# A change to a kernel

A Trainium2 kernel in raw Bass. Each change is traced through the code before it is run; then its result is given, and at the end why.

## The inputs

From the reference program:

~~~python
D_MODEL = 2048
BATCH = 1
SEQ = 256
DEPTH = 1
LRU_WIDTH = D_MODEL
LRU_BLOCKS = 16
LRU_BLOCK_DIM = LRU_WIDTH // LRU_BLOCKS
LRU_C = 8.0
CONV_WIDTH = 4
CONV_LEFT = 2
N_HEADS = 16
N_KV_HEADS = 4
HEAD_DIM = 128
GROUP = N_HEADS // N_KV_HEADS
ATTN_WIDTH = N_HEADS * HEAD_DIM
KV_WIDTH = N_KV_HEADS * HEAD_DIM
WINDOW = 128
BLOCK = 128
ROPE_THETA = 500000.0
ROT_DIM = HEAD_DIM // 4
NORM_EPS = 1e-6
IN_SPLITS = (LRU_WIDTH, LRU_WIDTH, ATTN_WIDTH, KV_WIDTH, KV_WIDTH, ATTN_WIDTH, D_MODEL, D_MODEL)
IN_WIDTH = sum(IN_SPLITS)
DEPTH_2 = 2
MIX_WIDTH = D_MODEL
A_HEAD_DIM = 64
A_WIDTH = 3 * D_MODEL // 8
A_Q_HEADS = A_WIDTH // A_HEAD_DIM
A_KV_HEADS = A_Q_HEADS // 3
A_GROUP = A_Q_HEADS // A_KV_HEADS
A_KV_WIDTH = A_KV_HEADS * A_HEAD_DIM
ATTN_BLOCK = 128
ROT_DIM_2 = A_HEAD_DIM // 4
B_WIDTH = D_MODEL // 4
B_CONV_WIDTH = 31
C_HEAD_DIM = 128
C_HEADS = (MIX_WIDTH - A_WIDTH - B_WIDTH) // C_HEAD_DIM
C_WIDTH = C_HEADS * C_HEAD_DIM
C_CONV_WIDTH = 4
CHUNK = 64
def setup_inputs(seed=0):
    out = dict(first_inputs(seed))
    for name, value in second_inputs(seed + 1).items():
        if name != "x":
            out[name + "_2"] = value
    return out
def setup_inputs(seed=0):
    import zlib
    import numpy as np
    out = dict(_drawn_inputs(seed))
    spreads = {}
    factors = {'lru_b_r': 8.0,
     'lru_b_i': 8.0,
     'attn_sink': 8.0,
     'norm_post_w': 3.465,
     'norm_w_2': 4.269,
     'q_norm_w_2': 8.0,
     'k_norm_w_2': 8.0,
     'sinks_2': 5.041,
     'b_conv_b_2': 7.038,
     'b_ln_w_2': 8.0,
     'b_ln_b_2': 8.0,
     'b_pw_b_2': 8.0,
     'c_onorm_w_2': 7.333}
    for name, (base, spread) in spreads.items():
        noise = np.random.default_rng([zlib.crc32(name.encode()), seed]).standard_normal(out[name].shape)
        drawn = base * np.exp(spread * noise) if base else spread * noise
        out[name] = __import__('jax').numpy.asarray(drawn.astype(out[name].dtype))
    for name, factor in factors.items():
        out[name] = (out[name] * factor).astype(out[name].dtype)
    return out
~~~

## The kernel

This version passes the check below. Parts that the changes do not touch are left out, as marked.

~~~python
import math
from collections import namedtuple
from contextlib import ExitStack, contextmanager
import numpy as np
import concourse.bass as bass
from concourse import mybir
F32 = mybir.dt.float32
F32R = mybir.dt.float32r
I32 = mybir.dt.int32
ACT = mybir.ActivationFunctionType
ALU = mybir.AluOpType
AX_X = mybir.AxisListType.X
P = 128
D = 2048
T = 256
KT = D // P
SLOT_COLS = 2048
SBUF_END = 229344
HALF_K = KT // 2
# ... lines 20 to 25 stand in the diff
ROPE_THETA = 500000.0
LRU_PASSES = KT // 2
KV_HEADS_1, HEAD_DIM_1, ROT_1 = 4, 128, 32
LAYERS = 2
HEAD_DIM_2, HEADS_2, ROT_2 = 64, 12, 16
B_TILES = 4
TAPS_B = 31
# ... lines 33 to 44 left out
def constant_columns():
    cols, parts, at = {}, [], 0
    def put(name, a):
        nonlocal at
        a = np.asarray(a, np.float32).reshape(P, -1)
        cols[name] = (at, a.shape[1])
# ... lines 51 to 87 left out
    return cols, np.concatenate(parts, 1)
# ... lines 89 to 93 left out
def phase(nc, name, sems, late=(), closing=None):
    with ExitStack() as stack:
        def sbuf(n, shape, dt=F32):
            return stack.enter_context(nc.sbuf_tensor(f"{name}_{n}", shape, dt))
        named = {n: stack.enter_context(nc.semaphore(f"{name}_{n}")) for n in sems.split()}
        s = record(**named, sbuf=sbuf, all=[sem for n, sem in named.items() if n not in late])
        yield s
        with nc.Block() as block:
            @block.sync
            def _(sp):
# ... lines 104 to 108 left out
            def _(pool):
# ... lines 110 to 112 left out
            def _(act):
# ... lines 114 to 116 left out
            def _(dve):
# ... lines 118 to 120 left out
            def _(pe):
                for sem in s.all[4::5]:
                    pe.sem_clear(sem)
def constant(k, name, p=P):
# ... lines 125 to 141 left out
def chain(engine, sem, since=0):
# ... lines 143 to 158 left out
        here = at[0]
# ... lines 160 to 167 left out
def round_chunk(act, k, s, since, c):
    act.wait_ge(s.xscaled, since.xscaled + c + 1)
    act.activation(k.xn_hi[:, chunk(c)], k.x_whole[:, chunk(c)], ACT.Copy).then_inc(s.chunked, 1)
def split_chunk(dve, k, s, since, c):
    dve.wait_ge(s.chunked, since.chunked + c + 1)
    dve.tensor_tensor(k.xn_lo[:, chunk(c)], k.x_whole[:, chunk(c)], k.xn_hi[:, chunk(c)].bitcast(F32), ALU.subtract).then_inc(s.normed, 1)
def spread_root(pe, k, s, since, split):
    pe.wait_ge(s.rooted, since.rooted + 2)
    pe.wait_ge(s.xsplit, since.xsplit + split)
# ... lines 177 to 179 left out
class Ring:
    def __init__(self, k, s, first, ready, last):
        self.k, self.s, self.first, self.ready, self.last = k, s, first, ready, last
# ... lines 183 to 187 left out
    def load(self, sp, n):
# ... lines 189 to 192 left out
        sp.dma_start(self.k.w_raw[:, self.place(n)], self.k.w[self.first + n]).then_inc(self.loaded[self.place(n)], 16)
    def round(self, act, n):
        if n < self.ready or n >= self.last:
            return
        act.wait_ge(self.loaded[self.place(n)], 16 * ((self.first + n) // SLOTS + 1))
        act.activation(self.k.w_hi[:, self.place(n)], self.k.w_raw[:, self.place(n)], ACT.Copy).then_inc(self.s.rounded, 1)
    def residual(self, dve, n):
# ... lines 200 to 203 left out
        dve.tensor_tensor(self.k.w_lo[:, at], self.k.w_raw[:, at], self.k.w_hi[:, at].bitcast(F32), ALU.subtract)\
           .then_inc(self.s.split, 1)
    def residual_part(self, dve, n, part):
# ... lines 207 to 209 left out
        here = slice(512 * part, 512 * part + 512)
# ... lines 211 to 213 left out
        if part == 3:
            ins.then_inc(self.s.split, 1)
    def await_slot(self, pe, n):
        pe.wait_ge(self.s.split, self.count(n))
# ... lines 218 to 280 left out
def first_parts(k, t, s):
    nc = k.nc
    z, aux = k.z, k.aux
    put, goto = k.put, k.goto
    ring = Ring(k, s, 0, 0, SLOTS_1 + AHEAD)
# ... lines 286 to 290 left out
    padded = put("padded", [P, 2, T + 4])
# ... lines 292 to 296 left out
    S = [put(f"S{p}", [P, 2, 2, T]) for p in range(2)]
# ... lines 298 to 339 left out
    x_in = (s.x0, s.x1, s.x2, s.x3)
# ... lines 341 to 352 left out
    def sync(sp):
        for h in range(2):
            for m in range(2):
                sp.dma_start(x_first[:, m, half(m, h)], t["x"][:, m, half(m, h)]).then_inc(x_in[2 * m + h], 16)
        for q in range(4):
            sp.dma_start(k.w_raw[:, 0, Q * q:Q * q + Q], k.w[0][:, Q * q:Q * q + Q]).then_inc(quarter[q], 16)
# ... lines 359 to 369 left out
        sp.dma_start(k.norm_w[:], t["p2"][0, :, P2_NORM:P2_NORM + KT]).then_inc(s.w2_in, 16)
# ... lines 371 to 391 left out
        sp.wait_ge(s.w2_in, 16)
# ... lines 393 to 401 left out
    def scalar(act):
        act.wait_ge(s.eps, 1)
        act.activation(k.warm[:], k.eps[:], ACT.Sqrt)
        for h in range(2):
            for m in range(2):
                act.wait_ge(x_in[2 * m + h], 16)
# ... lines 408 to 410 left out
        act.wait_ge(s.averaged, 1)
        act.activation(k.root[:], k.mean[:], ACT.Sqrt, bias=k.eps[:]).then_inc(s.rooted, 1)
        def round_quarter(q):
            act.wait_ge(quarter[q], 16)
            here = slice(Q * q, Q * q + Q)
            act.activation(k.w_hi[:, 0, here], k.w_raw[:, 0, here], ACT.Copy).then_inc(s.first_rounded if q < 3 else s.rounded, 1)
        def scale_second(c):
            act.wait_ge(s.rooted, 2)
            here = slice(Q * c, Q * c + Q)
            act.activation(x_first[:, 1, here], x_first[:, 1, here], ACT.Copy, scale=k.root[:, 1:2]).then_inc(s.ascaled, 1)
        def round_x(c):
            for j in range(4 * c, 4 * c + 4):
                act.wait_ge(s.turned, j + 1)
                act.activation(k.xn_hi[:, j], aux[j % 4][:, 0:T], ACT.Copy, scale=col(P1_NORM, j)).then_inc(s.xrounded, 1)
# ... lines 425 to 433 left out
        for q in range(4):
            here = slice(Q * q, Q * q + Q)
            act.activation(k.w_hi[:, 1, here], k.w_raw[:, 1, here], ACT.Copy).then_inc(s.second_rounded if q < 3 else s.rounded, 1)
# ... lines 437 to 470 left out
        def input_copy(i, b):
# ... lines 472 to 474 left out
            else:
                act.wait_ge(s.cleared, 1)
            act.activation(padded[:, b, 2:2 + T], tile(b), ACT.Copy).then_inc(s.ucopied, 1)
        def round_y(i):
            act.wait_ge(s.dsteps, 8 * i + 8)
            act.activation(k.y_hi[:, 2 * i:2 * i + 2], y[:], ACT.Copy).then_inc(s.rounded_y, 1)
        for i in range(LRU_PASSES + 1):
# ... lines 482 to 498 left out
            if i == 2:
                act.wait_ge(s.rchain, RCHAIN_1 + 8)
                act.activation(sin_1[:, :, 0:16], rest_1[:, :, 0:16], ACT.Sin, scale=-1.0).then_inc(s.rlooked, 1)
# ... lines 502 to 509 left out
        for m in range(2):
            act.activation(q_tok[:, m], z[m][:, 0:Q], ACT.Copy).then_inc(s.kcopied, 1)
        ring.round(act, SLOT_V + 3)
        ring.round(act, SLOT_V + 4)
        for h in range(2):
            act.wait_ge(s.kturned, h + 1)
            act.activation(keys[:, 2 * h:2 * h + 2], both(aux[2 + h]), ACT.Copy).then_inc(s.keyed, 1)
# ... lines 517 to 527 left out
        def copy_weights(c, p):
            act.wait_ge(flipped[p], c + 1)
            for h in range(2):
                act.activation(S[p][:, h], both(aux[2 * p + h]), ACT.Copy).then_inc(fcopied[p], 1)
        def round_yb(c, p):
            act.wait_ge(yout[p], c + 1)
            act.activation(yb_hi[:, 4 * c + 2 * p:4 * c + 2 * p + 2], y_now[p][:], ACT.Copy).then_inc(yrounded[p], 1)
# ... lines 535 to 554 left out
        for c in range(4):
            n = SLOT_ATT + 8 * c
            if c == 0:
                act.wait_ge(s.used, SLOT_V + 4)
                for m in range(2):
                    act.activation(values[:, m], z[2 + m][:, 0:Q], ACT.Copy).then_inc(s.vcopied, 1)
            finish_chunk(c - 1, n)
            act.wait_ge(s.used, n + 4)
            for m in range(2):
                act.activation(q_tok[:, m], z[m][:, 0:Q], ACT.Copy).then_inc(s.qcopied, 1)
            ring.round(act, n + 7)
            for h in range(2):
                act.wait_ge(s.qturned, 2 * c + h + 1)
                act.activation(q_turned[:, 2 * h:2 * h + 2], both(aux[2 + h]), ACT.Copy).then_inc(s.qevac, 1)
# ... lines 569 to 576 left out
        def sigmoids(out, first, c, sem):
            act.wait_ge(s.used, first + 4 * c + 4)
# ... lines 579 to 592 left out
        def round_merged(c):
            for j in range(4 * c, 4 * c + 4):
                act.wait_ge(s.mturned, j + 1)
                act.activation(k.xn_hi[:, j], aux[j % 4][:, 0:T], ACT.Copy).then_inc(s.mrounded, 1)
# ... lines 597 to 608 left out
        def squares_out(c):
# ... lines 610 to 612 left out
            for m in range(2):
# ... lines 614 to 617 left out
                act.activation(junk[:, m, 0:Q], pair(c)[m], ACT.Square, scale=D ** -0.5, accum_out=oss[:, m, c:c + 1]).then_inc(s.osq, 1)
# ... lines 619 to 631 left out
        act.activation(k.post_root[:], oss_sum[:], ACT.Sqrt, bias=k.eps[:]).then_inc(s.orstd, 1)
    def vector(dve):
        dve.memset(padded[:], 0.0).then_inc(s.cleared, 1)
        dve.wait_ge(s.squared, 4)
        dve.tensor_reduce(k.mean[:], k.squares[:, :, 0:2], AX_X, ALU.add).then_inc(s.averaged, 1)
# ... lines 637 to 642 left out
        def split_quarter(q):
# ... lines 644 to 648 left out
            dve.tensor_tensor(k.w_lo[:, 0, here], k.w_raw[:, 0, here], k.w_hi[:, 0, here].bitcast(F32), ALU.subtract)\
               .then_inc(s.first_split if q < 3 else s.split, 1)
        def split_x(c):
            for j in range(4 * c, 4 * c + 4):
                dve.wait_ge(s.xrounded, j + 1)
                dve.scalar_tensor_tensor(out=k.xn_lo[:, j], in0=aux[j % 4][:, 0:T], scalar=col(P1_NORM, j),
                                         in1=k.xn_hi[:, j].bitcast(F32), op0=ALU.mult, op1=ALU.subtract).then_inc(s.xsplit, 1)
# ... lines 656 to 667 left out
        for q in range(4):
# ... lines 669 to 673 left out
            dve.tensor_tensor(k.w_lo[:, 1, here], k.w_raw[:, 1, here], k.w_hi[:, 1, here].bitcast(F32), ALU.subtract)\
               .then_inc(s.second_split if q < 3 else s.split, 1)
# ... lines 676 to 714 left out
        def split_y(i):
            dve.wait_ge(s.rounded_y, i + 1)
            dve.tensor_tensor(k.y_lo[:, 2 * i:2 * i + 2], y[:], k.y_hi[:, 2 * i:2 * i + 2].bitcast(F32),
                              ALU.subtract).then_inc(s.ydone, 1)
# ... lines 719 to 806 left out
        def split_yb(c, p):
            dve.wait_ge(yrounded[p], c + 1)
            at = 4 * c + 2 * p
            dve.tensor_tensor(yb_lo[:, at:at + 2], y_now[p][:], yb_hi[:, at:at + 2].bitcast(F32), ALU.subtract)\
# ... lines 811 to 864 left out
        def split_merged(c):
            for j in range(4 * c, 4 * c + 4):
                dve.wait_ge(s.mrounded, j + 1)
                dve.tensor_tensor(k.xn_lo[:, j], aux[j % 4][:, 0:T], k.xn_hi[:, j].bitcast(F32), ALU.subtract)\
                   .then_inc(s.msplit, 1)
        for c in range(4):
# ... lines 871 to 879 left out
                flink = chain(dve, s.fchain)
                dve.wait_ge(s.fin, 32)
                flink(lambda: dve.tensor_copy(angle_2[:], pos_2[:]))
                flink(lambda: dve.tensor_scalar(angle_2[:], angle_2[:], f_2[:, 0:1], None, ALU.mult))
# ... lines 884 to 893 stand in the diff
                gate_b(3)
            elif c == 1:
                dve.wait_ge(s.post_in, 16)
            if c:
                weigh(c - 1)
            ring.residual(dve, n + 3)
            ring.residual(dve, n + 4)
            if c == 0:
# ... lines 902 to 913 stand in the diff
            if j % 4 == 0:
                pe.wait_ge(s.scaled, min(2 * c + 2, 3 + c))
            if j % 4 == 0 and c >= 2:
                pe.wait_ge(s.ascaled, c - 1)
# ... lines 918 to 922 left out
        def first_rows(kk):
            if kk == 12:
                pe.wait_ge(s.split, 1)
            elif kk % 4 == 0:
                pe.wait_ge(s.first_split, kk // 4 + 1)
            pe.wait_ge(s.xsplit, kk + 1)
# ... lines 929 to 941 left out
        def second_rows(kk):
            if kk == 12:
                pe.wait_ge(s.split, 2)
# ... lines 945 to 1082 left out
        for c in range(4):
            if c < 2:
                pe.wait_ge(s.pb, 2 * (c + 3))
            else:
                pe.wait_ge(s.ow, 2 * (c - 1))
# ... lines 1088 to 1096 left out
    k.x_in, k.weighed = x_t, merged
    return record(sync=sync, scalar=scalar, vector=vector, tensor=tensor, gpsimd=gpsimd)
LAYER_SEMS = (
    "loaded0 loaded1 loaded2 loaded3 loaded4 rounded split used "
    "p2_in narrow_in tables_in "
    "joined turned xsplit squared_x averaged rooted spread rowed whole xscaled chunked normed gscaled "
    "cleared gsig opened taps "
# ... lines 1104 to 1112 left out
    "ux0 ux1 ucopied0 ucopied1 xturned0 xturned1 xx0 xx1 uu0 uu1 ucopy0 ucopy1 ww0 ww1 wt0 wt1 "
    "ws vnew kv so sstate ocopied osq orstd on oturned osteps ygated orounded olo "
    "xin added out_half stored weight_in")
FIRST_COUNTS = {
    "rounded": 155, "split": 155, "used": 152, "p1_in": 16, "ident_in": 16,
    "consts_in": 32, "x0": 16, "x1": 16, "x2": 16, "x3": 16, "eps": 1, "squared": 4, "averaged": 1, "rooted": 2,
    "first0": 16, "first1": 16, "first2": 16, "first_rounded": 3, "first_split": 3, "second_rounded": 3,
    "second_split": 3, "scaled": 6, "ascaled": 2, "turned": 16, "xrounded": 16, "xsplit": 16, "weights0": 64,
    "weights1": 64, "gated": 16, "cleared": 1, "chain": 26, "exped": 1, "ucopied": 16, "conv": 64, "gsig": 16,
# ... lines 1122 to 1127 left out
    "msplit": 16, "fin": 32, "fchain": 18, "flooked": 2, "xt_in": 16, "post_in": 16, "w2_in": 16, "out_half": 1,
    "osq": 8, "ow": 8, "osum": 1, "orstd": 1, "oroot": 1,
}
LAYER_COUNTS = {
    "p2_in": 16, "tables_in": 144,
    "narrow_in": 32, "xin": 16, "weight_in": 16, "whole": 28, "rounded": 68, "squared_x": 2, "rooted": 2, "gsig": 4,
    "chunked": 4, "kcopied": 2, "emptied": 44, "krstd": 2, "qcopied": 6, "rstd": 6, "rounded12": 1, "zcopied": 6, "negexp": 1,
# ... lines 1135 to 1141 stand in the diff
    "amat0": 1, "intra0": 1, "xdone0": 6, "kscaled1": 2, "vscaled1": 2, "ucopied0": 5, "amat1": 1, "intra1": 1, "xdone1": 6,
    "ucopied1": 5, "wt0": 2, "sstate": 14, "ocopied": 4, "vnew": 3, "wt1": 2, "on": 4, "osteps": 8, "ygated": 3, "olo": 3,
    "added": 8, "turned": 28, "used": 68, "spread": 1, "kturned": 2, "qturned": 6, "bg": 1, "rows_in": 16, "scored0": 3,
    "sums": 1, "flipped0": 3, "scored1": 3, "mixed0": 3, "flipped1": 3, "summed": 6, "mixed1": 3, "bsummed": 1, "bsquares": 1,
    "rows": 3, "bmixed": 4, "kflipped0": 1, "vflipped0": 1, "kk0": 1, "qk0": 1, "kflipped1": 1, "aturned0": 1, "vflipped1": 1,
    "ux0": 5, "kk1": 1, "xx0": 5, "qk1": 1, "xturned0": 4, "aturned1": 1, "ux1": 5, "xx1": 5, "xturned1": 4, "uu0": 1,
    "ww0": 1, "kv": 3, "so": 4, "ws": 3, "uu1": 1, "ww1": 1, "oturned": 4, "out_half": 1, "cleared": 2, "prepared": 4,
    "ylo": 6, "weighted": 6, "bylo": 4, "stored": 0,
}
def shared_names():
    first, layer = B1_SEMS.split(), LAYER_SEMS.split()
    spare = [n for n in first if n not in layer]
    fresh = [n for n in layer if n not in first]
    own = fresh[:SEMAPHORES - len(first)]
    taken = dict(zip(fresh[len(own):], spare))
    return own, {n: taken[n] if n in taken else n for n in layer}
# ... lines 1158 to 1179 left out
def layer_parts(k, t, s, layer):
    nc = k.nc
    z, aux = k.z, k.aux
    more = layer + 1 < LAYERS
    H, G, B = C_HEADS, C_HEADS // 2, B_TILES
    PAD = TAPS_C - 1
    M = 13
    own, place = shared_names()
    since = record(**{n: FIRST_COUNTS.get(place[n], 0) + layer * count for n, count in LAYER_COUNTS.items()})
    ring = Ring(k, s, SLOTS_1 + layer * SLOTS_2, AHEAD, SLOTS_2 + (AHEAD if more else 0))
    goto = k.goto
    def put(name, shape, dt=F32):
        return k.put(f"{name}_{layer}", shape, dt)
# ... lines 1193 to 1214 left out
    assert goto(units_at) <= second_at, "first units"
# ... lines 1216 to 1237 left out
    S = [put(f"S{p}", [P, 2, 3 * P]) for p in range(2)]
# ... lines 1239 to 1244 left out
    before, not_before = put("before", [P, CHUNK]), put("not_before", [P, CHUNK])
# ... lines 1246 to 1257 left out
    padded = put("padded", [P, 3, PAD + T])
# ... lines 1259 to 1281 left out
    uu, ucopy, ww, wt = (s.uu0, s.uu1), (s.ucopy0, s.ucopy1), (s.ww0, s.ww1), (s.wt0, s.wt1)
    uu_since, ucopy_since, ww_since, wt_since = (since.uu0, since.uu1), (since.ucopy0, since.ucopy1), (since.ww0, since.ww1), (since.wt0, since.wt1)
# ... lines 1284 to 1295 left out
    def pair(c):
        return (z[2 - 2 * (c % 2)][:, 0:Q], z[3 - 2 * (c % 2)][:, 0:Q])
# ... lines 1298 to 1313 left out
    def part_of(hf):
        return slice(CHUNK * hf, CHUNK * hf + CHUNK)
    def at_half(r, hf):
        return slice(P * r + CHUNK * hf, P * r + CHUNK * hf + CHUNK)
# ... lines 1318 to 1320 left out
        return 2 * h + 2 * (h // 2)
    def states(c):
        return 2 + 6 * c
    def halves_of_heads():
# ... lines 1325 to 1330 stand in the diff
        return slice(Q * c, Q * c + Q)
    def kv_of(u, h):
        return (2 * u + h) // 3
    x_in = k.x_in
    first_c = 3 if layer else 0
    kept_before = 2 * 16 + layer * 8 * 16
    wholes = KT - 4 * first_c
    k.x_in = x_t
    def sync(sp):
        ring.load(sp, 3)
# ... lines 1341 to 1349 stand in the diff
        sp.dma_start(sink_row[:], t["sinks_2"][layer:layer + 1].to_broadcast([P, HEADS_2])).then_inc(s.tables_in, 16)
        ring.load(sp, 6)
        sp.dma_start(mask[:], constant(k, "window_2")).then_inc(s.tables_in, 16)
        sp.dma_start(cumulate[:], constant(k, "cumulate")).then_inc(s.tables_in, 16)
# ... lines 1354 to 1359 left out
        sp.dma_start(pw[:].rearrange("p a n -> p (a n)"), k.pw[layer]).then_inc(s.tables_in, 16)
        there, arrived = (t["state"], k.kept) if more else (t["out"], s.stored)
        for n in range(8, SLOTS_2 + AHEAD):
            ring.load(sp, n)
            if n == 12:
                sp.wait_ge(s.used, since.used + 8)
                sp.dma_start(turn[:], constant(k, "turn_2")).then_inc(s.narrow_in, 16)
                sp.dma_start(v_rest[:].rearrange("p k n -> p (k n)"), k.v_rest[layer]).then_inc(s.narrow_in, 16)
                sp.dma_start(rows[:].rearrange("p a n -> p (a n)"), k.rows_c[layer:layer + 1].to_broadcast([P, 2 * H]))\
# ... lines 1369 to 1374 left out
            if n == SLOT_OUT2 + 4 and more:
                sp.dma_start(k.norm_w[:], t["p2"][layer + 1, :, P2_NORM:P2_NORM + KT]).then_inc(s.weight_in, 16)
            if n in (SLOT_OUT2 + 11, SLOT_OUT2 + 13, SLOT_OUT2 + 17):
                c = (SLOT_OUT2 + 11, SLOT_OUT2 + 13, SLOT_OUT2 + 17).index(n)
                for m in range(2):
                    sp.wait_ge(s.added, since.added + 2 * c + m + 1)
                    sp.dma_start(there[:, m, cols(c)], x_t[:, m, cols(c)]).then_inc(arrived, 16)
        for m in range(2):
            sp.wait_ge(s.added, since.added + 7 + m)
            sp.dma_start(there[:, m, cols(3)], x_t[:, m, cols(3)]).then_inc(arrived, 16)
        if more:
            sp.wait_ge(s.weight_in, since.weight_in + 16)
    def scalar(act):
        if layer == 0:
            act.wait_ge(k.first.w2_in, 16)
# ... lines 1390 to 1411 stand in the diff
        for n in range(1, SLOT_KV):
            ring.round(act, n + 3)
            if n % 2 == 0:
                gate_in(n // 2 - 1)
# ... lines 1416 to 1420 left out
        def key_in(b):
# ... lines 1422 to 1424 left out
            act.activation(q_raw[1][:, b], tile(2 + b), ACT.Copy, scale=col(P2_KN)).then_inc(s.kcopied, 1)
            act.activation(q_sq[:, b], tile(2 + b), ACT.Square).then_inc(s.emptied, 1)
        def root(bank, out, sem, before):
            act.activation(out, both(bank), ACT.Ln, bias=k.eps[:], scale=1.0 / HEAD_DIM_2).then_inc(sem, 1)
            act.wait_ge(sem, before + 1)
            act.activation(out, out, ACT.Exp, scale=-0.5).then_inc(sem, 1)
# ... lines 1431 to 1434 left out
        act.activation(v_rest_hi[:], v_rest[:], ACT.Copy).then_inc(s.rounded12, 1)
# ... lines 1436 to 1441 left out
        for b in range(2):
            act.activation(z12[:, b, 0::2], z[b][:, T:V_COLS:2], ACT.Copy).then_inc(s.zcopied, 1)
            for hf in range(2):
                act.activation(z12[part_of(1 - hf), b, 1::2], z[b][part_of(hf), T + 1:V_COLS:2], ACT.Copy).then_inc(s.zcopied, 1)
            act.activation(values[:, b], tile(b), ACT.Copy).then_inc(s.emptied, 1)
        def query_in(j):
# ... lines 1448 to 1455 left out
            act.activation(q_raw[i % 2][:, j % 2], tile(bank_of(SLOT_Q + j)), ACT.Copy, scale=col(P2_QN)).then_inc(s.qcopied, 1)
# ... lines 1457 to 1483 left out
        def exps(u):
            p, c = u % 2, u // 2
            act.wait_ge(soft[p], soft_since[p] + M * c + 6)
            for h in range(2):
                for b in range(2):
                    i = 2 * h + b
                    there = S[p][:, h, 0:P] if b == 0 else S[p][:, h, P:3 * P]
                    act.activation(there, there, ACT.Exp, bias=small[p][:, 1, i:i + 1],
# ... lines 1492 to 1494 left out
        def copy_weights(u):
            p, c = u % 2, u // 2
            act.wait_ge(flipped[p], flipped_since[p] + c + 1)
            for h in range(2):
                act.activation(S[p][:, h], aux[2 * p + h][:, 0:3 * P], ACT.Copy).then_inc(fcopied[p], 1)
        def round_a(u):
            p, c = u % 2, u // 2
            act.wait_ge(yout[p], yout_since[p] + c + 1)
            act.activation(k.y_hi[:, u], y_now[p][:], ACT.Copy).then_inc(yrounded[p], 1)
        def head_in(h, i):
# ... lines 1505 to 1508 left out
            else:
                act.wait_ge(s.cleared, since.cleared + 2)
            if h:
                act.wait_ge(s.silued, since.silued + silus_before(h))
            act.activation(padded[:, i, PAD:PAD + T], tile(bank_of(n)), ACT.Copy).then_inc(s.copied, 1)
            w = P2_CCONV + 3 * H * (TAPS_C - 1) + 3 * h + i
            act.activation(conv[:, i], tile(bank_of(n)), ACT.Copy, scale=col(w)).then_inc(s.emptied, 1)
# ... lines 1516 to 1534 left out
        def root_qk(h):
# ... lines 1536 to 1540 left out
            act.activation(std[:], std[:], ACT.Exp, scale=-0.5).then_inc(s.std, 1)
# ... lines 1542 to 1552 left out
        def branch_root():
            act.wait_ge(s.bsquares, since.bsquares + 1)
            act.activation(bstd[:], z[3][:, 0:T], ACT.Ln, bias=k.eps[:], scale=1.0 / (B * P)).then_inc(s.bstd, 1)
            act.wait_ge(s.bstd, since.bstd + 1)
            act.activation(bstd[:], bstd[:], ACT.Exp, scale=-0.5).then_inc(s.bstd, 1)
# ... lines 1558 to 1561 left out
        def branch_round(b):
            act.wait_ge(s.bsteps, since.bsteps + b + 1)
            act.activation(k.y_hi[:, 6 + b], yb_now[:, (b + 2) % B], ACT.Copy).then_inc(s.byrounded, 1)
# ... lines 1565 to 1604 left out
        def end_keys(r):
            act.wait_ge(s.scalars, since.scalars + 3)
            for h in range(H):
# ... lines 1608 to 1610 left out
                act.activation(chains[r].k_end[:, h], bank[:, P * (h % 3):P * (h % 3) + P], ACT.Copy, scale=sc[:, 1, r, h:h + 1])\
                   .then_inc(kended[r], 1)
        def turned_a(r):
            act.wait_ge(aturned[r], aturned_since[r] + 1)
            act.activation(chains[r].AT[:], six(banks[r][0]), ACT.Copy).then_inc(acopied[r], 1)
        def turned_x(r, level):
            act.wait_ge(xturned[r], xturned_since[r] + level - 1)
            act.activation(chains[r].XT[:], six(banks[r][1]), ACT.Copy).then_inc(xtdone[r], 1)
        def keep_solved(r):
            act.wait_ge(uu[r], uu_since[r] + 1)
            for e in range(2):
                act.activation(chains[r].solved[:, e], three(banks[r][e]), ACT.Copy).then_inc(ucopy[r], 1)
        def root_outputs(c):
            act.wait_ge(s.ocopied, since.ocopied + c + 1)
            junk_o = before_decay[:, 0].rearrange("p h t -> p (h t)")
            for g in range(G):
                act.activation(junk_o[:, P * g:P * g + P], o_sb[c % 2][:, g], ACT.Square, accum_out=dss[:, c, g:g + 1])\
                   .then_inc(s.osq, 1)
            act.wait_ge(s.osq, since.osq + G * c + G)
            act.activation(drstd[:, c], dss[:, c], ACT.Ln, bias=k.eps[:], scale=1.0 / C_DIM).then_inc(s.orstd, 1)
            act.wait_ge(s.orstd, since.orstd + 2 * c + 1)
            act.activation(drstd[:, c], drstd[:, c], ACT.Exp, scale=-0.5).then_inc(s.orstd, 1)
# ... lines 1633 to 1676 left out
        for g in range(G):
            act.wait_ge(s.ygated, since.ygated + g + 1)
            at = 10 + 2 * g
            act.activation(k.y_hi[:, at:at + 2], o_gated[:, g % 2], ACT.Copy).then_inc(s.orounded, 1)
        def square(c):
            for m in range(2):
                act.wait_ge(s.added, since.added + 2 * c + m + 1)
                act.activation(k.junk[:, (2 * c + m) % 4 * Q:(2 * c + m) % 4 * Q + Q], x_t[:, m, cols(c)], ACT.Square, scale=D ** -0.5,
                               accum_out=k.squares[:, m, c:c + 1])
        def round_next(c):
            if c == 0:
                act.wait_ge(s.weight_in, since.weight_in + 16)
            for j in range(4 * c, 4 * c + 4):
                act.wait_ge(s.turned, since.turned + KT + j + 1)
                act.activation(k.raw_hi[:, j], aux[j % 4][:, 0:T], ACT.Copy, scale=k.norm_w[:, j:j + 1])
                act.activation(k.x_whole[:, j], aux[j % 4][:, 0:T], ACT.Copy, scale=k.norm_w[:, j:j + 1]).then_inc(s.whole, 1)
        for n in range(SLOT_OUT2 + 3, SLOTS_2):
            ring.round(act, n + 3)
            if more and n in OUT_TURNS:
                round_next(OUT_TURNS.index(n))
                square(OUT_TURNS.index(n))
# ... lines 1698 to 1719 stand in the diff
        dve.wait_ge(s.squared_x, since.squared_x + 2)
        dve.tensor_reduce(k.mean[:], k.squares[:] if layer else k.squares[:, :, 0:1], AX_X, ALU.add).then_inc(s.averaged, 1)
        dve.wait_ge(s.rooted, since.rooted + 1)
        dve.reciprocal(k.root[:], k.root[:]).then_inc(s.rooted, 1)
# ... lines 1724 to 1734 left out
        def open_branch(j):
            if j == 0:
                dve.wait_ge(s.cleared, since.cleared + 1)
# ... lines 1738 to 1740 left out
        def tap(at):
            n, first = at % TAPS_B, 2 * (at // TAPS_B)
            if at == 0:
                dve.wait_ge(s.p2_in, since.p2_in + 16)
            if n == 0:
                dve.wait_ge(s.opened, since.opened + first + 2)
            for b in (first, first + 1):
# ... lines 1748 to 1751 left out
                else:
                    dve.wait_ge(s.taps, since.taps + 2 * at + b - first - 1)
# ... lines 1754 to 1760 left out
        for n in range(1, SLOT_KV):
# ... lines 1762 to 1764 left out
            if n == 1:
                dve.wait_ge(s.spread, since.spread + 1)
                dve.tensor_copy(k.root_row[:], aux[0][:, 0:T]).then_inc(s.rowed, 1)
                dve.wait_ge(s.rowed, since.rowed + 1)
            if n % 2 == 0:
# ... lines 1770 to 1775 stand in the diff
                taps(1)
        split_chunk(dve, k, s, since, 3)
        scale_gate(3)
        ring.residual(dve, SLOT_KV + 3)
        open_scaled(3)
        taps(4)
        for n in range(SLOT_KV + 1, SLOT_KV + 4):
            ring.residual(dve, n + 3)
            if n == SLOT_KV + 2:
                dve.wait_ge(s.rounded12, since.rounded12 + 1)
                dve.tensor_tensor(v_rest_lo[:], v_rest[:], v_rest_hi[:].bitcast(F32), ALU.subtract).then_inc(s.split12, 1)
# ... lines 1787 to 1866 left out
        def normalise(u):
# ... lines 1868 to 1874 left out
            for h in range(2):
                for b in range(2):
                    i = 2 * h + b
                    there = S[p][:, h, 0:P] if b == 0 else S[p][:, h, P:3 * P]
                    dve.tensor_scalar(there, there, m[:, 0, i:i + 1], None, ALU.mult).then_inc(soft[p], 1)
# ... lines 1880 to 1887 left out
        def convolve(h, i):
            dve.wait_ge(s.copied, since.copied + 3 * h + i + 1)
            for tap in range(TAPS_C - 1):
# ... lines 1891 to 1895 left out
                dve.scalar_tensor_tensor(out=conv[:, i], in0=padded[:, i, tap:tap + T], scalar=col(w), in1=conv[:, i],
# ... lines 1897 to 1933 left out
        def scalars_in():
# ... lines 1935 to 1937 left out
            dve.tensor_tensor(sc[:, 3], cum[:, 1], cum[:, 0], ALU.subtract).then_inc(s.scalars, 1)
# ... lines 1939 to 1942 left out
        dve.wait_ge(s.cleared, since.cleared + 2)
# ... lines 1944 to 1998 left out
        def grow_queries(g):
# ... lines 2000 to 2002 left out
            for i in range(2):
                q = qk[:, 2 * (2 * g + i)].rearrange("p (r t) -> p r t", r=2)
                there = grown[g][:].rearrange("p (r h) t -> p r h t", r=2)[:, :, i]
                dve.wait_ge(s.norm, since.norm + 2 * (2 * g + i) + 1)
                dve.tensor_tensor(there, q, there, ALU.mult).then_inc(s.gout, 1)
# ... lines 2008 to 2050 left out
        def new_values(c):
            dve.wait_ge(s.ws, since.ws + c)
            dve.wait_ge(ucopy[c // 2], ucopy_since[c // 2] + 2)
            dve.tensor_tensor(vnew[:], chains[c // 2].solved[:, c % 2], three(aux[3]), ALU.subtract).then_inc(s.vnew, 1)
# ... lines 2055 to 2071 left out
        def norm_outputs(c):
            dve.wait_ge(s.orstd, since.orstd + 2 * c + 2)
# ... lines 2074 to 2124 left out
        for g in range(G):
# ... lines 2126 to 2128 left out
            if g:
                at = 10 + 2 * g - 2
                dve.wait_ge(s.orounded, since.orounded + g)
                dve.tensor_tensor(k.y_lo[:, at:at + 2], o_gated[:, (g - 1) % 2], k.y_hi[:, at:at + 2].bitcast(F32), ALU.subtract)\
                   .then_inc(s.olo, 1)
        dve.wait_ge(s.orounded, since.orounded + G)
        dve.tensor_tensor(k.y_lo[:, 14:16], o_gated[:, 0], k.y_hi[:, 14:16].bitcast(F32), ALU.subtract).then_inc(s.olo, 1)
        ring.residual(dve, SLOT_OUT2 + 5)
        def add(c):
            if c < 3:
                dve.wait_ge(s.used, since.used + SLOT_OUT2 + OUT_LAST[c] + 1)
            for m in range(2):
# ... lines 2141 to 2144 left out
                dve.tensor_tensor(x_t[:, m, cols(c)], pair(c)[m], x_t[:, m, cols(c)], ALU.add).then_inc(s.added, 1)
        def split_next(c):
            dve.wait_ge(s.whole, since.whole + KT + 4 * c + 4)
            dve.tensor_tensor(k.raw_lo[:, chunk(c)], k.x_whole[:, chunk(c)], k.raw_hi[:, chunk(c)].bitcast(F32), ALU.subtract).then_inc(s.xsplit, 1)
# ... lines 2149 to 2154 left out
                split_next(OUT_TURNS.index(n))
        add(3)
    def tensor(pe):
        if layer == 0:
# ... lines 2159 to 2165 stand in the diff
        if layer == 0:
            for j in range(4):
                turn_x(j)
        def first_rows(kk):
            if layer and kk == 4:
# ... lines 2171 to 2173 left out
            if kk >= 4 * first_c:
                pe.wait_ge(s.xsplit, since.xsplit + kk - 4 * first_c + 1)
                if kk + 4 < KT:
                    pe.wait_ge(s.whole, since.whole + kk + 1)
# ... lines 2178 to 2181 left out
        for j in range(B):
            if j >= 2:
                pe.wait_ge(s.opened, since.opened + j - 1)
            ring.features(pe, 2 * j, tile(2 - 2 * (j % 2)), k.raw_hi, k.raw_lo, None if j else first_rows)
            ring.features(pe, 2 * j + 1, tile(3 - 2 * (j % 2)), k.raw_hi, k.raw_lo)
            if j == 0:
                pe.wait_ge(s.whole, since.whole + wholes)
# ... lines 2189 to 2202 left out
        for kk in range(KT - 2 * V_ROWS):
            row = 2 * V_ROWS + kk
            for m in range(2):
                t = slice(P * m, P * m + P)
# ... lines 2207 to 2228 left out
        def scores(u):
# ... lines 2230 to 2237 left out
            for h in range(2):
                here = slice(64 * h, 64 * h + 64)
                for b in range(2):
                    there = slice(0, P) if b == 0 else slice(P, 3 * P)
                    ins = pe.matmul(aux[2 * p + h][:, there], q_rot[here, c, p, P * b:P * b + P],
# ... lines 2243 to 2252 left out
        def mix(u):
            p, c = u % 2, u // 2
            pe.wait_ge(fcopied[p], fcopied_since[p] + 2 * c + 2)
            for h in range(2):
                at = 64 * kv_of(u, h)
                here = slice(64 * h, 64 * h + 64)
# ... lines 2259 to 2486 left out
        def turn_next(c):
            pe.wait_ge(s.added, since.added + 2 * c + 2)
            if c:
                pe.wait_ge(s.whole, since.whole + KT + 4 * c)
# ... lines 2491 to 2514 left out
            if more and SLOT_OUT2 + i + 1 in OUT_TURNS:
                turn_next(OUT_TURNS.index(SLOT_OUT2 + i + 1))
    def gpsimd(pool):
        if layer:
# ... lines 2519 to 2524 stand in the diff
        pool.memset(padded[:], 0.0).then_inc(s.cleared, 1)
        pool.wait_ge(s.tables_in, since.tables_in + 144)
        pool.wait_ge(s.scalars, since.scalars + 1)
        for r in range(2):
            here = over(cum[:, 0, r], H, CHUNK)
            pool.tensor_tensor(before_decay[:, r], masks(before), here, ALU.add).then_inc(s.prepared, 1)
            pool.tensor_tensor(until_decay[:, r], masks(not_before), here, ALU.subtract).then_inc(s.prepared, 1)
        pool.wait_ge(s.gexped, since.gexped + 2)
        def split_a(u):
            p, c = u % 2, u // 2
            pool.wait_ge(yrounded[p], yrounded_since[p] + c + 1)
            pool.tensor_tensor(k.y_lo[:, u], y_now[p][:], k.y_hi[:, u].bitcast(F32), ALU.subtract).then_inc(s.ylo, 1)
        def branch_split(b):
            pool.wait_ge(s.byrounded, since.byrounded + b + 1)
            pool.tensor_tensor(k.y_lo[:, 6 + b], yb_now[:, (b + 2) % B], k.y_hi[:, 6 + b].bitcast(F32), ALU.subtract).then_inc(s.bylo, 1)
        for u in range(4):
            split_a(u)
        for g in range(G):
# ... lines 2543 to 2545 left out
            for r in range(2):
                there = before_decay[:, r, 2 * g:2 * g + 2]
                pool.tensor_tensor(there, there, over(beta[:, r, 2 * g:2 * g + 2], 2, CHUNK), ALU.mult).then_inc(s.weighted, 1)
# ... lines 2549 to 2551 left out
def whole(k, t):
# ... lines 2553 to 2558 left out
    with phase(nc, "all", B1_SEMS + " " + " ".join(own), (place["stored"],), lambda sp, s: closing(sp, at_layer(s))) as s:
        def at_layer(s):
            every = s._asdict()
            return record(sbuf=s.sbuf, **{n: every[there] for n, there in place.items()})
        later = at_layer(s)
        parts = [first_parts(k, t, s)]
        k.first = s
        parts += [layer_parts(k, t, later, layer) for layer in range(LAYERS)]
        with nc.Block() as block:
            @block.sync
            def _(sp):
# ... lines 2570 to 2572 left out
            def _(act):
# ... lines 2574 to 2576 left out
            def _(dve):
# ... lines 2578 to 2580 left out
            def _(pe):
# ... lines 2582 to 2584 left out
            def _(pool):
# ... lines 2586 to 2589 left out
def build(nc, t):
    with ExitStack() as stack:
# ... lines 2592 to 2606 left out
        k.post_root, k.warm = put("post_root", [P, 2]), put("warm", [P, 1])
        k.root_row = put("root_row", [P, T])
        k.norm_w = put("norm_w", [P, KT])
# ... lines 2610 to 2616 left out
        k.x_whole = put("x_whole", [P, KT, T])
        k.raw_at = k.middle + 3840
        goto(k.raw_at)
        k.raw_hi, k.raw_lo = (put(n, [P, KT, T], F32R) for n in ("raw_hi", "raw_lo"))
        k.kept = stack.enter_context(nc.semaphore("kept"))
        k.z = [stack.enter_context(nc.psum_tensor(f"z{n}", [P, 2 * T], F32)) for n in range(4)]
        k.aux = [stack.enter_context(nc.psum_tensor(f"aux{n}", [P, 2 * T], F32)) for n in range(4)]
        whole(k, t)
# ... lines 2625 to 2635 left out
def token_slots(matrix, columns):
    return np.stack([matrix[Q * q:Q * q + Q, c:c + Q].reshape(4, P, Q).transpose(1, 0, 2).reshape(P, SLOT_COLS)
                     for c in columns for q in range(4)], 0)
def wide(start):
    return [start + Q * c for c in range(4)]
# ... lines 2641 to 2645 left out
def lay_out(x, norm_pre_w, w_in, conv_w, conv_b, lru_w_r, lru_b_r, lru_w_i, lru_b_i, lru_lambda, attn_sink, w_proj_a,
# ... lines 2647 to 2654 left out
    att = [part for c in range(4) for part in (token_slots(w, [q0 + Q * c]), feature_slots(w, tiles(ga0 + Q * c, 4)))]
# ... lines 2656 to 2688 left out
def kernel(**inputs):
# ... lines 2690 to 2696 left out
    t["state"] = nc.dram_tensor("state_dram", (P, 2, D), F32, kind="Internal").ap()
# ... lines 2698 to 2701 left out
~~~

## The check

Each version is built for the chip and then run in the instruction-level simulator with its race detector on. The run must end, and the outputs must be finite and agree with the reference within bounds. A version can fail by a data race, a semaphore race, a deadlock, NaN or inf, wrong values, a read of memory that it has not written, or a refusal by the build. The simulator fills memory that was never written with NaN and refuses most reads of bytes that still belong to an earlier tile.

## Change 1, to the kernel above

~~~diff
--- before.py
+++ after.py
@@ -20,6 +20,7 @@
 Q = 512
 SLOTS = 5
 AHEAD = 3
+WARM = 18
 V_COLS, V_STEP, V_ROWS = 268, 272, 7
 NORM_EPS = 1e-6
 NEG = -1e30
@@ -884,10 +885,11 @@
             if c == 1:
                 reduce_angles(flink, dve, angle_2[:], turns_2[:], rest_2[:], (s.flooked, 1))
             ring.residual(dve, n + 6)
-        def weigh(c):
-            for m in range(2):
+        def weigh(c, halves=(0, 1)):
+            for m in halves:
                 dve.wait_ge(s.osq, 2 * c + m + 1)
                 dve.tensor_tensor(merged[:, c, m], pair(c)[m], post[:, Q * c:Q * c + Q], ALU.mult).then_inc(s.ow, 1)
+        k.weigh_last = lambda: weigh(3, (1,))
         for c in range(4):
             n = SLOT_OUT + 4 * c
             if c == 0:
@@ -902,12 +904,15 @@
                 split_merged(3)
             ring.residual(dve, n + 5)
             ring.residual(dve, n + 6)
-        weigh(3)
         dve.wait_ge(s.osq, 8)
         dve.tensor_reduce(oss_sum[:], oss[:], AX_X, ALU.add).then_inc(s.osum, 1)
+        weigh(3, (0,))
         dve.wait_ge(s.orstd, 1)
         dve.reciprocal(k.post_root[:], k.post_root[:]).then_inc(s.oroot, 1)
     def tensor(pe):
+        pe.wait_ge(s.cleared, 1)
+        for _ in range(WARM):
+            pe.matmul(z[3][:, 0:T], padded[:, 0, 0:P], padded[:, 1, 0:T], start=True, stop=True)
         pe.wait_ge(s.ident_in, 16)
         def turn_x(j):
             c = j // 4
@@ -1135,7 +1140,7 @@
     "gexped": 2, "exped0": 15, "copied": 18, "fcopied0": 6, "yrounded0": 3, "exped1": 15, "scexps": 2, "silued": 18,
     "squared": 6, "fcopied1": 6, "std": 12, "yrounded1": 3, "bsquared": 4, "bstd": 2, "grown": 3, "lsig": 4, "decays": 6,
     "kended0": 6, "byrounded": 4, "kended1": 6, "acopied0": 1, "xtdone0": 7, "acopied1": 1, "xtdone1": 7, "ucopy0": 2,
-    "osq": 12, "orstd": 8, "ucopy1": 2, "orounded": 3, "joined": 8, "xsplit": 19, "averaged": 1, "split": 68, "rowed": 1,
+    "osq": 12, "orstd": 8, "ucopy1": 2, "orounded": 3, "joined": 10, "xsplit": 19, "averaged": 1, "split": 68, "rowed": 1,
     "gscaled": 8, "opened": 4, "xscaled": 4, "normed": 4, "taps": 124, "kroped": 4, "keyed": 8, "roped": 12, "split12": 1,
     "gchain": 27, "sinkready": 2, "soft0": 39, "scalars": 3, "conv": 54, "soft1": 39, "yout0": 3, "norm": 12, "yout1": 3,
     "centred": 4, "bln": 4, "masked": 12, "hid": 4, "bsteps": 4, "ended": 3, "gout": 6, "kscaled0": 2, "vscaled0": 2,
@@ -1325,6 +1330,8 @@
         return [(h, hf) for h in range(H) for hf in range(2)]
     def pairs_of(c):
         return [(2 * g + o, g, part_of(half_of(o, c))) for g in range(G) for o in range(2)]
+    def whole_on_dve(j):
+        return layer == 0 and j % 2 == 1
     def col(at):
         return params[:, at:at + 1]
     def cols(c):
@@ -1341,9 +1348,10 @@
         ring.load(sp, 4)
         if layer == 0:
             sp.wait_ge(k.first.oroot, 1)
+            sp.wait_ge(k.first.ow, 8)
         sp.dma_start(params[:], k.p2[layer]).then_inc(s.p2_in, 16)
         if layer == 0:
-            sp.wait_ge(s.joined, since.joined + 8)
+            sp.wait_ge(s.joined, since.joined + 10)
             for m in range(2):
                 sp.dma_start(t["state"][:, m], x_in[:, m]).then_inc(k.kept, 16)
         ring.load(sp, 5)
@@ -1390,22 +1398,22 @@
             act.wait_ge(k.first.oroot, 1)
         for j in range(4 * first_c, KT):
             act.wait_ge(s.turned, since.turned + j - 4 * first_c + 1)
-            act.activation(k.raw_hi[:, j], aux[j % 4][:, 0:T], ACT.Copy, scale=k.norm_w[:, j:j + 1])
-            act.activation(k.x_whole[:, j], aux[j % 4][:, 0:T], ACT.Copy, scale=k.norm_w[:, j:j + 1]).then_inc(s.whole, 1)
-            if j == 7:
-                ring.round(act, 3)
+            if whole_on_dve(j):
+                act.activation(k.raw_hi[:, j], aux[j % 4][:, 0:T], ACT.Copy, scale=k.norm_w[:, j:j + 1]).then_inc(s.whole, 1)
+            else:
+                act.activation(k.raw_hi[:, j], aux[j % 4][:, 0:T], ACT.Copy, scale=k.norm_w[:, j:j + 1])
+                act.activation(k.x_whole[:, j], aux[j % 4][:, 0:T], ACT.Copy, scale=k.norm_w[:, j:j + 1]).then_inc(s.whole, 1)
         for m in range(2):
             if layer:
                 x, total = x_in[:, m, cols(3)], k.squares[:, m, 3:4]
             else:
-                act.wait_ge(s.joined, since.joined + 8)
+                act.wait_ge(s.joined, since.joined + 10)
                 x, total = x_in[:, m], k.squares[:, m, 0:1]
             after(act, s.squared_x, since.squared_x + m)
             act.activation(k.junk[:, 0:Q if layer else D], x, ACT.Square, scale=D ** -0.5, accum_out=total).then_inc(s.squared_x, 1)
         act.wait_ge(s.averaged, since.averaged + 1)
         act.activation(k.root[:], k.mean[:], ACT.Sqrt, bias=k.eps[:]).then_inc(s.rooted, 1)
-        if layer:
-            ring.round(act, 3)
+        ring.round(act, 3)
         def gate_in(j):
             act.wait_ge(s.gscaled, since.gscaled + 2 * j + 1)
             act.activation(gsig[:, j % 2], gsig[:, j % 2], ACT.Sigmoid).then_inc(s.gsig, 1)
@@ -1698,22 +1706,35 @@
     def vector(dve):
         if layer == 0:
             dve.wait_ge(k.first.oroot, 1)
-            dve.wait_ge(k.first.ow, 8)
             dve.wait_ge(k.first.xt_in, 16)
+        def join_part(c, m, here):
+            there = x_in[:, m, cols(c)][:, here]
+            dve.scalar_tensor_tensor(out=there, in0=k.weighed[:, c, m, here], scalar=k.post_root[:, m:m + 1], in1=there,
+                                     op0=ALU.mult, op1=ALU.add).then_inc(s.joined, 1)
         def join(c):
             for m in range(2):
-                there = x_in[:, m, cols(c)]
-                dve.scalar_tensor_tensor(out=there, in0=k.weighed[:, c, m], scalar=k.post_root[:, m:m + 1], in1=there,
-                                         op0=ALU.mult, op1=ALU.add).then_inc(s.joined, 1)
+                join_part(c, m, slice(0, Q))
         def split_x(c):
             for j in range(4 * c, 4 * c + 4):
                 dve.wait_ge(s.whole, since.whole + j - 4 * first_c + 1)
-                dve.tensor_tensor(k.raw_lo[:, j], k.x_whole[:, j], k.raw_hi[:, j].bitcast(F32), ALU.subtract).then_inc(s.xsplit, 1)
+                if whole_on_dve(j):
+                    dve.scalar_tensor_tensor(out=k.raw_lo[:, j], in0=aux[j % 4][:, 0:T], scalar=k.norm_w[:, j:j + 1],
+                                             in1=k.raw_hi[:, j].bitcast(F32), op0=ALU.mult, op1=ALU.subtract)
+                    dve.tensor_scalar(k.x_whole[:, j], aux[j % 4][:, 0:T], k.norm_w[:, j:j + 1], None, ALU.mult).then_inc(s.xsplit, 1)
+                else:
+                    dve.tensor_tensor(k.raw_lo[:, j], k.x_whole[:, j], k.raw_hi[:, j].bitcast(F32), ALU.subtract).then_inc(s.xsplit, 1)
         if layer:
             split_x(3)
         else:
-            join(0)
+            dve.wait_ge(k.first.ow, 7)
+            dve.wait_ge(k.first.w2_in, 16)
+            for here in (slice(0, Q // 2), slice(Q // 2, Q)):
+                for m in range(2):
+                    join_part(0, m, here)
             for c in range(4):
+                if c == 0:
+                    k.weigh_last()
+                    dve.wait_ge(k.first.ow, 8)
                 if c < 3:
                     join(c + 1)
                 split_x(c)
@@ -1770,6 +1791,7 @@
                 open_scaled(n // 2 - 1)
             if n >= 4:
                 dve.wait_ge(s.whole, since.whole + wholes)
+                dve.wait_ge(s.xsplit, since.xsplit + wholes)
                 scale_chunk(dve, k, s, n - 4)
             if n >= 5:
                 split_chunk(dve, k, s, since, n - 5)
@@ -2159,7 +2181,7 @@
             pe.wait_ge(k.first.consts_in, 32)
         def turn_x(j):
             if layer == 0:
-                pe.wait_ge(s.joined, since.joined + 2 * (j // 4) + 2)
+                pe.wait_ge(s.joined, since.joined + (2 * (j // 4) + 4 if j >= 2 else 2))
             for m in range(2):
                 ins = pe.transpose(aux[j % 4][:, P * m:P * m + P], x_in[:, m, P * j:P * j + P], k.ident[:])
             ins.then_inc(s.turned, 1)
@@ -2519,6 +2541,7 @@
             pool.wait_ge(s.added, since.added)
         else:
             pool.wait_ge(k.first.oroot, 1)
+            pool.wait_ge(k.first.ow, 8)
         pool.memset(padded_b[:], 0.0).then_inc(s.cleared, 1)
         pool.wait_ge(k.kept, 2 * 16)
         pool.wait_ge(s.rowed, since.rowed + 1)
~~~

### Trace

1. The hunks in order:
   - `WARM = 18` is a new constant.
   - First `vector`: `weigh` takes `halves`. `k.weigh_last` holds the (3, m=1) half. The tail becomes reduce, `weigh(3, (0,))`, reciprocal.
   - First `tensor`: 18 matmuls into z[3] from `padded`, after `cleared` >= 1.
   - `LAYER_COUNTS["joined"]` goes from 8 to 10.
   - `whole_on_dve(j)`: layer 0, odd j.
   - `sync`: wait on `ow` 8 before the `params` load; `joined` + 10 before the state store.
   - `scalar`: odd j writes only `raw_hi`; `ring.round(act, 3)` moves after the root.
   - Layer `vector`: join 0 in quarters, weigh_last, then DVE produces `raw_lo` and `x_whole` for odd j.
   - `scale_chunk` gains a wait on `xsplit`. `turn_x` has new thresholds. `gpsimd` waits on `ow` 8.

2. Warm matmuls: who writes `padded` first? `dve.memset(padded[:], 0.0).then_inc(s.cleared, 1)` fills all of [128, 2, 260], and PE waits for 1. The slices 0:128 and 0:256 lie inside it and are F32. The output is 256 fp32 columns, half of a bank, with start=True. Could ACT rewrite `padded` during these reads? `input_copy` copies `tile(b)`, a PE result produced later in the queue, and the Trainium skill's tensor page says matmuls start and complete in program order. z[3] has no earlier reader. The later pool increments of `cleared` lie behind `oroot`. This hunk closes.

3. `joined` by hand, layer 0. The quarters run here=0:256 with m=0,1, giving 1, 2, then here=256:512, giving 3, 4. join(1), (2), (3) give 6, 8, 10. `turn_x`: j=0,1 read columns 0..255 and wait for 2. j=2,3 wait for 2*0+4=4. j=4..7 wait for 6, j=8..11 for 8, j=12..15 for 10. Each threshold equals what its columns need. The total is 10, matching the constant, both waits and `since` of layer 1, where no join runs.

4. Does the order of joins and splits cycle? DVE: join 0, weigh_last, join(1), split_x(0), and so on. split_x(0) needs `whole` 1..4, which ACT gives after `turned` 1..4, and PE issues those four transposes before its rows. PE at kk=0 waits for `xsplit` 1 and `whole` 1 before the transpose of j=4 that overwrites aux[0]. For j=12, `joined` 10 comes from join(3), which precedes split_x(2). PE reaches that transpose after kk=8, needing `xsplit` 9 from split_x(2). ACT's squares wait for `joined` 10 only after its copy loop. No cycle forms.

5. Odd j, say j=1. ACT writes `raw_hi[:,1]` from aux[1] and increments `whole` to 2. DVE waits for `whole` + 2, so it reads aux[1] after ACT is finished. `raw_lo` = aux*norm_w - raw_hi and `x_whole` = aux*norm_w; the increment sits on the second instruction. Can PE overwrite aux[1] with j=5 first? The wait `xsplit` + kk + 1 covers DVE and `whole` + kk + 1 covers ACT. Meanwhile ACT works on aux[2], another bank. Each DVE instruction has one PSUM tensor input, which is legal, and the subtraction is the same as before. `whole` is still 16 plus 12 = 28; `xsplit` is 16 plus 3 = 19.

6. New readers. `norm_w` is now read on DVE: `dve.wait_ge(k.first.w2_in, 16)` covers its load. Its reload at SLOT_OUT2+4 comes far later, behind PE work that needed `xsplit`. `x_whole` is now partly written on DVE and read by `scale_chunk` on the same engine; the skill's vector page says a same-engine read after write needs a semaphore. `dve.wait_ge(s.xsplit, since.xsplit + wholes)` asks for 16 in layer 0 and 4 in layer 1, both reached by split_x. ACT's `round_chunk` follows `xscaled`. This closes.

7. Moved `round(3)`: the next round printed is n+3=4 in the loop from n=1, so the order of `rounded` is kept. Does a DVE residual of slot 3 stand before `averaged`? The hunk ends with `split_x(c)`, and the next printed line is the wait on `squared_x`, so none stands there. Layer 1 already used this position.

8. The late half of weigh: `merged[:,3,1]` is written after `oroot`. Its waits: `osq` 8, held since the reduce. `ow` is 6 + 1 = 7 before join 0, then 8. join 0 reads chunk 0, which 7 covers. join(3) reads `merged[:,3,1]` after `ow` 8. Can PE overwrite the bank of `pair(3)[1]`? The first layer-0 PE writes are transposes to aux. The features go to tile banks and wait for `xsplit` + 1, which comes from split_x(0), behind the `ow` 8 wait on DVE. That wait shields the bank, given that the pair is in z; its definition in the first part is left out.

9. Who relied on `oroot` to mean that `post` and `merged` were free? The `params` load now waits for `ow` 8, the pool memset too, and the later table loads stand behind `joined` 10. ACT's `raw_hi` and even `x_whole` copies can start at `joined` 2, before weigh_last has read `post[:, 1536:2048]`. `raw_hi` starts at `k.middle + 3840`; the place of `post` is left out. `merged` and `x_t` already lived beside those copies, since join(3) followed the copies of j=0..7. Whether `post` does cannot be settled from the printed lines.

10. Is `ow` shared with a layer name through `taken`? The spare names go to the tail of the fresh list. `joined` stands near the head of `LAYER_SEMS` and would be among the names with their own semaphore, though the number is not printed. A late name would increment only after `ow` 8. No early clash shows.

11. Weighing: thresholds, aux bank handoffs, `norm_w` and the same-engine read all close on printed waits. The riskiest access is the `post` and z read in `weigh_last` after `oroot`. The bank is closed by `xsplit` behind `dve.wait_ge(k.first.ow, 8)`; the bytes are closed for DMA and pool by the new `ow` waits, and for ACT's first copies only by an unseen layout. A pass is forecast, with an SBUF race as the remaining danger.

Verdict before the run: it passes the check (chance of passing: 76 in 100).

### Result

The version passed the check. It also gave the right result on a Trainium2 chip.

## Why change 1 passed

A near version failed with a data race:

~~~text
RaceCondition: Single-core race (core 0)
READ(post_128) without proper synchronization with prior op WRITE(padded_b_0_196) which is Pool instruction #24, but this READ is only synchronized with Pool instructions through #23.
Prior Instruction I-20076 :  PL Memset wait:S[all_oroot]>=1 out=[dt.float32@padded_b_0_196_set:[[1144, 128], [1, 1144]]] mode=Const constant=0  update:S[all_cleared]++1
Current Instruction I-4408 : DVE TensorTensor wait:S[all_osq]>=8 out=[dt.float32@merged_125_set+3584:[[4096, 128], [1, 512]]] in=[dt.float32@z3_set:[[512, 128], [1, 512]], dt.float32@post_128_set+1536:[[2048, 128], [1, 512]]] op=AluOpType.mult  update:S[all_ow]++1
~~~

From that version to this one:

~~~diff
--- before.py
+++ after.py
@@ -1349,4 +1349,5 @@
         if layer == 0:
             sp.wait_ge(k.first.oroot, 1)
+            sp.wait_ge(k.first.ow, 8)
         sp.dma_start(params[:], k.p2[layer]).then_inc(s.p2_in, 16)
         if layer == 0:
@@ -2541,4 +2542,5 @@
         else:
             pool.wait_ge(k.first.oroot, 1)
+            pool.wait_ge(k.first.ow, 8)
         pool.memset(padded_b[:], 0.0).then_inc(s.cleared, 1)
         pool.wait_ge(k.kept, 2 * 16)
~~~

The weak point is `k.weigh_last`, which moves the (3, m=1) product behind `oroot`. It still reads `post[:, 1536:2048]` and z3. Before the change, `weigh(3)` preceded the reciprocal that raises `oroot` on DVE, so `oroot` also meant that `post` had been read for the last time.

The near version kept `oroot` as Pool's only gate. Its message names the pair: Pool `memset(padded_b[:], 0.0)`, waiting only for `all_oroot` >= 1, against the DVE read of `post_128_set+1536` that raises `all_ow`. The checker found them unordered in memory they share.

This version adds `pool.wait_ge(k.first.ow, 8)`. The eighth `ow` increment belongs to that same DVE instruction, so the memset starts after the read has completed. The deciding rule, from the code and the message, is that another engine may reuse storage only after a wait that covers its last reader.

The twin wait before `sp.dma_start(params[:], ...)` guards another write formerly gated by `oroot`. No message names it, and removing it alone was not run. The z3 operand is protected otherwise: the feature matmuls wait for `xsplit`, which DVE raises only after its `ow` 8 wait.

The trace in hindsight. The forecast was right. Step 9 decided it: it asked who used `oroot` to mean that `post` was free, and it named both new `ow` 8 waits. Step 8 gave the other half, the z3 shield. 

Step 8's assumption that `pair(3)[1]` lies in z is confirmed by the message, which prints z3 as the operand. Step 9's open doubt, whether ACT's first copies overlap `post`, rested on left-out placement; the check found no race there, and one right chip result does not prove its absence. Step 10 leaned on the unprinted value of `SEMAPHORES` and on the left-out names of `B1_SEMS`; the place of `joined` in `LAYER_SEMS` is printed.

To carry over. When a read is moved behind the semaphore that used to certify it was finished, list every engine and DMA that reuses the read's storage on that semaphore, and check that each now waits for an increment that covers the moved instruction.
